# A change to a kernel

A Trainium2 kernel in raw Bass. Each change is traced through the code before it is run; then its result is given, and at the end why.

## The inputs

From the reference program:

~~~python
D_MODEL = 1024
BATCH = 1
SEQ = 2048
DEPTH = 1
D_MIX = D_MODEL
HG_HEADS = 4
HG_DK = 128
HG_DV = 128
HG_WIDTH = HG_HEADS * HG_DV
HG_CHUNK = 64
AT_HEADS = 8
AT_HEAD_DIM = 64
AT_WIDTH = AT_HEADS * AT_HEAD_DIM
DILATED_PATTERNS = ((128, 1), (512, 4), (2048, 16))
ATT_BLOCK = 128
ROPE_THETA = 10000.0
NORM_EPS = 1e-6
IN_SPLITS = (HG_HEADS * HG_DK, HG_HEADS * HG_DK, HG_WIDTH, HG_WIDTH,
             AT_WIDTH, AT_WIDTH, AT_WIDTH, AT_WIDTH)
IN_COLS = sum(IN_SPLITS)
kernel_name = "hgrn2_dilated_attn_parallel_hybrid"
_drawn_inputs = setup_inputs
def setup_inputs(seed: int = 0) -> dict:
    key = jax.random.key(seed)
    ks = jax.random.split(key, 8)
    x = jax.random.normal(ks[0], (BATCH, SEQ, D_MODEL), jnp.float32)
    norm_w = 1.0 + 0.02 * jax.random.normal(ks[1], (DEPTH, D_MODEL), jnp.float32)
    w_in = jax.random.normal(ks[2], (DEPTH, D_MODEL, IN_COLS), jnp.float32) * D_MODEL ** -0.5
    hgrn_lb_logits = 0.5 * jax.random.normal(ks[3], (DEPTH + 1, HG_HEADS * HG_DK), jnp.float32)
    hg_norm_w = 1.0 + 0.02 * jax.random.normal(ks[4], (DEPTH, HG_HEADS * HG_DV), jnp.float32)
    w_out = jax.random.normal(ks[5], (DEPTH, D_MIX, D_MODEL), jnp.float32) * D_MIX ** -0.5
    final_norm_w = 1.0 + 0.02 * jax.random.normal(ks[6], (D_MODEL,), jnp.float32)
    return {"x": x, "norm_w": norm_w, "w_in": w_in, "hgrn_lb_logits": hgrn_lb_logits,
            "hg_norm_w": hg_norm_w, "w_out": w_out, "final_norm_w": final_norm_w}
def setup_inputs(seed=0):
    import zlib
    import numpy as np
    out = dict(_drawn_inputs(seed))
    spreads = {}
    factors = {'norm_w': 4.613, 'hgrn_lb_logits': 2.71, 'hg_norm_w': 7.514, 'final_norm_w': 2.738}
    for name, (base, spread) in spreads.items():
        noise = np.random.default_rng([zlib.crc32(name.encode()), seed]).standard_normal(out[name].shape)
        drawn = base * np.exp(spread * noise) if base else spread * noise
        out[name] = __import__('jax').numpy.asarray(drawn.astype(out[name].dtype))
    for name, factor in factors.items():
        out[name] = (out[name] * factor).astype(out[name].dtype)
    return out
~~~

## The kernel

This version passes the check below. Parts that the changes do not touch are left out, as marked.

~~~python
import itertools
from contextlib import ExitStack
import numpy as np
import concourse.bass as bass
from concourse import mybir
F32 = mybir.dt.float32
F32R = mybir.dt.float32r
I32 = mybir.dt.int32
ALU = mybir.AluOpType
ACT = mybir.ActivationFunctionType
P = 128
SEQ, D = 2048, 1024
# ... lines 13 to 16 left out
AT_BLOCKS = AT_UNITS * 4
AT_TILES = AT_UNITS * 16
# ... lines 19 to 23 left out
NEAR_SLOTS = 3
FAR_SLOTS = 6
# ... lines 26 to 33 left out
BT = SEQ // BLOCKS
CH = BT // P
# ... lines 36 to 52 left out
        tiles = [("T", u, tile + i) for i in range(HG_TILES[u][b])]
# ... lines 54 to 77 left out
def steps_before(kind, step):
    return sum(k == kind for k, _, _ in HG_STEPS[:HG_STEPS.index(step)])
# ... lines 80 to 95 left out
def far_runs(tile):
    runs, kk, many = [], 0, tile // CH % BLOCKS + 1
    while kk < many:
        run = min(many - kk, FAR_SLOTS - far_slot(tile, kk) % FAR_SLOTS)
        runs.append((kk, run))
        kk += run
# ... lines 102 to 104 left out
def build(nc, x, w_groups, w_units, w_out, norm_w, gate_g, lb_logits, final_w, rope, near_mask, far_mask, tri_masks, out):
# ... lines 106 to 109 left out
    wt_dram = nc.dram_tensor("mix_weights", (AT_BLOCKS, 2, 2, BT), F32, kind="Internal").ap()
    stat_dram = nc.dram_tensor("far_stats", (AT_BLOCKS, BT * 4), F32, kind="Internal").ap()
    with ExitStack() as ctx:
# ... lines 113 to 115 left out
        def sem(name):
            return ctx.enter_context(nc.semaphore(name))
        bank = [ctx.enter_context(nc.psum_tensor(f"bank{i}", [P, 512], F32)) for i in range(8)]
        U_HI, U_LO, W_AT, STAGE, IDENT, SG, VG, ROOM_AT, NW = 0, 16384, 32768, 40960, 41984, 42112, 42368, 42880, 57040
# ... lines 120 to 126 left out
        ident = at("ident", IDENT, [P])
# ... lines 128 to 134 left out
            def take(self, *shape):
                n = int(np.prod(shape))
                a = room[:, self.at:self.at + n]
                self.at += n
                assert self.at <= ROOM, self.at
                if len(shape) == 2:
                    a = a.rearrange("p (a b) -> p a b", a=shape[0])
                elif len(shape) == 3:
                    a = a.rearrange("p (a b c) -> p a b c", a=shape[0], b=shape[1])
                return a
# ... lines 145 to 152 left out
        qb, kb, fb, Ab, Rb, Vb = (r.take(BT) for _ in range(6))
        sgq, osq = r.take(BT), r.take(BT)
        base_k, base_q, lev8, lev16, lev32, lev64 = (r.take(BT) for _ in range(6))
# ... lines 156 to 158 left out
        states = [r.take(CH, P) for _ in range(2)]
        tot = {h: r.take(BT // h) for h in (8, 16, 32, 64, 128)}
        vg_blk = [r.take(CH, GC) for _ in range(2)]
# ... lines 162 to 164 left out
        xt = [p.take(D) for _ in range(2)]
        p2 = Room()
        p2.at = (3 * P + 2 * HG_UNITS + 2 + 3 * HG_UNITS + 16 + (HG_UNITS + 1) * P + P)
        xn = [p2.take(D) for _ in range(2)]
        xsq = p2.take(D)
        un = [p2.take(KT_N, P) for _ in range(2)]
        xt += [p2.take(D) for _ in range(2)]
# ... lines 172 to 179 left out
        def take(name, shape, dt=F32):
            where = spot[0]
            spot[0] += int(np.prod(shape))
            assert spot[0] <= NW, spot[0]
            return at(name, where, shape, dt), where
# ... lines 185 to 187 left out
        r1, _ = take("r1", [BT])
        t2, t2_at = take("t2", [BT])
        t3, _ = take("t3", [BT])
        turned = [at("turned0", t1_at, [2, BT], F32R), at("turned1", t2_at, [2, BT], F32R)]
        tab, tab_at = take("tab", [2, BT])
        wide = at("wide", tab_at, [2, BT])
        far_v, _ = take("far_v", [FAR_SLOTS, P])
        near_v, _ = take("near_v", [NEAR_SLOTS, P])
        p_far, _ = take("p_far", [2, BT])
        far_m, _ = take("far_m", [BT])
        gate, _ = take("gate", [BT])
        st_near = [take(f"st_near{s}", [CH, 4])[0] for s in range(2)]
# ... lines 200 to 206 stand in the diff
        wo_raw = [u_raw[:, :, 512 * s:512 * s + 512] for s in range(2)]
        strips = iter([U + SEQ * k + D + 512 * z for U in (U_HI, U_LO) for k in range(KT_N) for z in range(2)])
        def late(name, shape, dt=F32):
            where = [next(strips) for _ in range(int(np.prod(shape)) // 512)]
            assert where[-1] - where[0] < D
            return at(name, where[0], shape, dt)
        mT_hi = [late(f"mT_hi{s}", [KT_N, P], F32R) for s in range(2)]
        strip_of_lo = U_HI + SEQ * 2 + D
        mT_lo = [late(f"mT_lo{s}", [KT_N, P], F32R) for s in range(2)]
        xr = [late(f"xr{s}", [D]) for s in range(MX_SLOTS)]
# ... lines 217 to 232 left out
        for i, name in enumerate(("S3", "S4")):
            rows = slice(4 * i, 4 * i + 4)
            parts[name] = (mT_hi[0][:, rows, :], mT_lo[0][:, rows, :], mT_raw[:, rows, :])
# ... lines 236 to 248 left out
        def weights_step(n):
            return 2 if n == AT_BLOCKS - 1 else 1
# ... lines 251 to 271 left out
        lb_cur = sem("lb_cur")
        rs_half, dve_step, pool_step = sem("rs_half"), sem("dve_step"), sem("pool_step")
        a_ready, b_ready, z_ready = sem("a_ready"), sem("b_ready"), sem("z_ready")
        a_read, b_read, th_done = sem("a_read"), sem("b_read"), sem("th_done")
        z_done, roped, qk_hi = sem("z_done"), sem("roped"), sem("qk_hi")
        qk_lo, tab_landed = sem("qk_lo"), sem("tab_landed")
        ks_landed = [sem(f"ks_landed{h}") for h in range(2)]
        qd_landed = [sem(f"qd_landed{h}") for h in range(2)]
        mask_landed, s_ready, s_taken = sem("mask_landed"), sem("s_ready"), sem("s_taken")
        e_done, pt_mm, pt_near_far1 = sem("e_done"), sem("pt_mm"), sem("pt_near_far1")
        pt_far0, pv_mm, o_read = sem("pt_far0"), sem("pv_mm"), sem("o_read")
# ... lines 283 to 289 stand in the diff
        wo_landed = [sem(f"wo_landed{s}") for s in range(8)]
        wo_hi_done, wo_lo_pool, wo_lo_dve = sem("wo_hi_done"), sem("wo_lo_pool"), sem("wo_lo_dve")
        fw_landed, mT_mm, mhi_done = sem("fw_landed"), sem("mT_mm"), sem("mhi_done")
        mlo_done, y_ready, hsum_done = sem("mlo_done"), sem("y_ready"), sem("hsum_done")
        hsq_done, frs_done, fin_done = sem("hsq_done"), sem("frs_done"), sem("fin_done")
        fin_stored = [sem("fin_stored0"), sem("fin_stored1")]
        t_landed, t_made = [sem(f"t_landed{i}") for i in range(4)], sem("t_made")
        t_hi_done, t_lo_done = sem("t_hi_done"), sem("t_lo_done")
        part_hi, part_lo, sum_made, diff_made = sem("part_hi"), sem("part_lo"), sem("sum_made"), sem("diff_made")
        product_done, taken, p5_kept = sem("product_done"), sem("taken"), sem("p5_kept")
        xr_landed = [sem(f"xr_landed{i}") for i in range(MX_SLOTS)]
# ... lines 301 to 313 left out
        def dst_of(piece):
# ... lines 315 to 323 left out
            rows = slice(4 * half, 4 * half + 4)
            if kind == 2:
                return z_hi[:, rows, :], z_lo[:, rows, :], st_
            cols = slice(P * kind, P * kind + P)
            return w_hi[1][:, rows, cols], w_lo[1][:, rows, cols], st_
# ... lines 329 to 348 left out
        def _(sp):
            def after(semaphore, value):
                sp.wait_ge(semaphore, value)
                if not isinstance(value, int):
                    sp.sem_inc(passed_sp, 1)
            def load_piece(n, i):
                if not (isinstance(n, int) and 4 * n + i < 2):
                    after(lo_done, n * 4 + (i - 1))
                sp.dma_start(stage[i % 2][:, :, :],
                             w_groups[bass.ds(n, 1), :, 2 * i:2 * i + 2, :].rearrange("a p k c -> (a p) k c"))\
                    .then_inc(w_landed[i % 2], 16)
            def phase1_store(U, t, values=False):
                if values:
                    after(sig_done, U * 16 + (t + 1))
                    sp.dma_start(v_dram[U - HG_UNITS, t * P:(t + 1) * P, :], vg_tile[t % 2][:, :]).then_inc(vg_stored[t % 2], 16)
                    return
                after(gated, U * 16 + (t + 1))
                sp.dma_start(vg_dram[bass.ds(U, 1), t * P:(t + 1) * P, :].rearrange("a t c -> (a t) c"),
                             vg_tile[t % 2][:, :]).then_inc(vg_stored[t % 2], 16)
            for counted in (q_read, f_read, kt_read, st_ready, out_done0, out_done1, lev_ready, kt_mm,
                            u_mm, osq_done, rs_done, fk_ready, o_mm, out_stored0, out_stored1):
                sp.sem_inc(counted, ONE)
            sp.dma_start(nw[:, :], norm_w).then_inc(const_ready, 16)
            def load_x(t):
                sp.dma_start(xt[t % X_SLOTS], x[t * P:(t + 1) * P, :]).then_inc(x_landed[t % X_SLOTS], 16)
# ... lines 374 to 377 left out
            for i in (2, 3):
                sp.dma_start(first_raw(i), w_groups[0, :, 2 * i:2 * i + 2, :]).then_inc(w_first[i - 2], 16)
            load_x(2)
            load_x(3)
            sp.dma_start(lb_in, lb_logits).then_inc(lb_landed, 16)
            sp.dma_start(g_all, gate_g).then_inc(g_landed, 16)
            sp.dma_start(tri, tri_masks).then_inc(tri_landed, 16)
# ... lines 385 to 392 left out
            def load_vg(u, b):
# ... lines 394 to 396 left out
                sp.dma_start(vg_blk[b % 2], vg_dram[u, b * BT:(b + 1) * BT, :].rearrange("(c t) n -> t c n", c=CH))\
                    .then_inc(vg_loaded[b % 2], 16)
            for kind, u, i in HG_STEPS:
# ... lines 400 to 406 left out
                elif kind == "Z":
                    after((out_done0, out_done1)[i % 2], u * 2 + (i // 2 + 1 + ONE))
                    dst = mixed_dram[i * BT:(i + 1) * BT, u * P:(u + 1) * P]
                    sp.dma_start(dst.rearrange("(c t) n -> t c n", c=CH), vg_blk[i % 2][:, :, P:GC])\
# ... lines 411 to 419 left out
            def load_mixed(t):
                sp.dma_start(mx[t % MX_SLOTS][:, :], mixed_dram[t * P:(t + 1) * P, :]).then_inc(mx_landed[t % MX_SLOTS], 16)
            def load_residual(t):
                sp.dma_start(xr[t % MX_SLOTS][:, :], x[t * P:(t + 1) * P, :]).then_inc(xr_landed[t % MX_SLOTS], 16)
            def load_attended(t):
                sp.dma_start(at_in[t % AT_SLOTS][:, :, :],
                             at_dram.rearrange("(k p) s -> p k s", k=4)[:, :, t * P:(t + 1) * P]).then_inc(at_landed[t % AT_SLOTS], 16)
            def store_output(n):
                v, b = divmod(n, BLOCKS)
                sp.dma_start(at_dram[v * P:(v + 1) * P, b * BT:(b + 1) * BT], wide[:, 0, :]).then_inc(comb_stored, 16)
            def load_table(n):
                sp.dma_start(tab[:, :, :], rope[n % BLOCKS]).then_inc(tab_landed, 16)
            def load_unit_piece(piece):
                v, rest = (0, 4 + piece - HG_PIECES) if piece < HG_PIECES + 2 else divmod(piece - HG_PIECES + 4, 6)
                after(lo_done, piece - 1)
                sp.dma_start(stage[piece % 2][:, :, :].rearrange("p a b -> p (a b)"), w_units[v, rest]).then_inc(w_landed[piece % 2], 16)
            def load_near(T):
                v, t = divmod(T, TILES)
                src = v_dram[v // 2, t * P:(t + 1) * P, (v % 2) * P:(v % 2 + 1) * P]
                sp.dma_start(near_v[:, T % NEAR_SLOTS, :], src.rearrange("(m c) n -> c m n", c=CH))\
                    .then_inc(nv_landed[T % NEAR_SLOTS], 16)
            def load_far(T):
                v, t = divmod(T, TILES)
                for kk, many in far_runs(T):
                    z = far_slot(T, kk) % FAR_SLOTS
                    src = v_dram[v // 2, kk * BT:(kk + many) * BT, (v % 2) * P:(v % 2 + 1) * P]
                    sp.dma_start(far_v[:, z:z + many, :], src.rearrange("(k m c) n -> c m k n", c=CH, m=P)[T % CH])\
                        .then_inc(fv_landed[T % 2], 16)
            def gather_queries(n, h):
                for z in range(2):
                    src = turned[z][32 * h:32 * h + 32, :, :].bitcast(F32).rearrange("p a b -> p (a b)")
                    sp.dma_start(qd[(2 * n + h) % Q_SLOTS][64 * z:64 * z + 64, :, :].bitcast(F32).rearrange("p a b -> p (a b)"),
# ... lines 452 to 457 left out
            sp.dma_start(near_m[:, :], near_mask).then_inc(mask_landed, 16)
            sp.dma_start(far_m[:, :], far_mask).then_inc(mask_landed, 16)
            load_unit_piece(HG_PIECES)
            load_unit_piece(HG_PIECES + 1)
            for t in range(TILES):
# ... lines 463 to 465 left out
                if t in (5, 6):
                    gather_keys(sp, 0, (t - 5,))
# ... lines 468 to 471 left out
            for z in range(2):
                after(vg_stored[z], (DENSE + 1) * 128)
            load_near(0)
            load_near(1)
            load_far(0)
            def load_far_stats(n):
                after(stat_stored, 16 * (n + 1))
                if n >= 2:
                    after(wts_ready, n - 1)
                sp.dma_start(st_farn[n % 2][:, :, :],
# ... lines 482 to 491 stand in the diff
            for T in range(AT_TILES):
                n, i = divmod(T, CH)
                v, g = divmod(n, BLOCKS)
                if i == 0 and n >= 1:
                    load_far_stats(n - 1)
                if i == 0 and g >= 1 and v + 1 < AT_UNITS:
                    load_unit_piece(unit_pieces(v + 1)[2 * g - 2])
                    load_unit_piece(unit_pieces(v + 1)[2 * g - 1])
                if i == weights_step(n) and n >= 1:
                    store_weights(n - 1)
                    widen_weights(n - 1)
                if i == 2 and n + 1 < AT_BLOCKS:
# ... lines 504 to 507 left out
                    if g != 3:
                        gather_keys(sp, n + 1, (1,))
                if i == 3 and n + 1 < AT_BLOCKS:
                    after(s_ready, 3 * T + 2)
                    gather_queries(n + 1, 1)
                    if g == 3:
                        after(s_ready, 3 * T + 3)
                        gather_keys(sp, n + 1, (1,))
                if i == 3 and n + 2 < AT_BLOCKS:
                    after(b_read, n + 2)
                    if n >= 1:
                        after(comb_stored, 16 * n)
# ... lines 520 to 534 left out
                if i == weights_step(n) + 1 and n >= 1:
                    after(comb_done, n)
                    store_output(n - 1)
                if i == 3:
                    after(e_done, 4 * T + 4)
                    sp.dma_start(stat_dram[n].rearrange("(i w) -> i w", i=P),
                                 st_far[n % 2][:, :, :].rearrange("p a b -> p (a b)")).then_inc(stat_stored, 16)
                if T == AT_TILES - 5:
                    after(z_ready, AT_BLOCKS)
                    after(comb_stored, 16 * (AT_BLOCKS - 3))
# ... lines 545 to 547 left out
                if T == AT_TILES - 2:
                    sp.dma_start(fw[:, :], final_w).then_inc(fw_landed, 16)
# ... lines 550 to 554 left out
            def store(t):
                after(fin_done, t + 1)
                sp.dma_start(out[t * P:(t + 1) * P, :], sum_of(t)[:, :]).then_inc(fin_stored[t % 2], 16)
# ... lines 558 to 583 left out
            for p in range(2, PAIRS):
# ... lines 585 to 588 left out
                after(comb_stored, 16 * (AT_BLOCKS - 3 + first // CH))
# ... lines 590 to 604 left out
        def _(pe):
            def split_matmuls(dst, lhs_hi, lhs_lo, rhs_hi, rhs_lo, done, pieces=None):
                for k in range(KT_N):
                    if pieces is not None and k % 2 == 0:
                        pe.wait_ge(lo_done, pieces + k // 2 + 1)
# ... lines 610 to 615 left out
            def run(matmuls):
                for _ in matmuls:
                    pass
# ... lines 619 to 632 left out
            def x_transposes(t):
# ... lines 634 to 636 left out
                for k in range(KT_N):
                    last = nc.tensor.transpose(bank[1 + 2 * (t % 2) + k // 4][:, (k % 4) * P:(k % 4 + 1) * P],
                                               xn[t % 2][:, k * P:(k + 1) * P], ident[:, :])
                last.then_inc(xT_done, 1)
            def idle_transposes(many):
                for _ in range(many):
                    nc.tensor.transpose(bank[5][:, 0:P], ident[:, :], ident[:, :])
# ... lines 644 to 647 left out
            for t in range(TILES):
# ... lines 649 to 652 left out
                if t == 0:
                    run(itertools.islice(matmuls, 16))
                    x_transposes(2)
                run(matmuls)
# ... lines 657 to 671 left out
            def scan_block(u, b, beside):
                pe.wait_ge(lev_ready, u * 4 + (b + 1 + ONE))
                pe.wait_ge(kt_read, u * 4 + (b + ONE))
                for c in range(CH):
                    last = nc.tensor.transpose(bank[4][:, c * P:(c + 1) * P], kb[:, c * P:(c + 1) * P], ident[:, :])
                last.then_inc(kt_mm, 1)
                pe.wait_ge(lev_read, u * (4 * LEVELS) + (b * LEVELS + 2))
                for l, (ka, qa) in enumerate(level_ops):
                    for c in range(CH):
                        later = qa[:, c * P:(c + 1) * P].rearrange("p (n s h) -> p n s h", s=2, h=4 << l)[:, :, 1, :] if 0 < l < COMPACT else None
                        for z in range(1 if l >= COMPACT else 2):
                            keys = slice(c * P + 64 * z, c * P + 64 * z + 64)
                            if l == 0:
                                rows, cols, queries_ = z, level_cols(0, c), qa[:, keys]
                            elif l < COMPACT:
                                rows, cols, queries_ = z, level_cols(l, c), later
                            else:
                                rows, cols, queries_ = c % 2, level_cols(l, c // 2), qa[:, c * P + 64:(c + 1) * P]
                            last = nc.tensor.matmul(level_bank(l)[64 * rows:64 * rows + 64, cols], ka[:, keys], queries_, start=True, stop=True)
                    last.then_inc(lev_mm, 1)
                run(itertools.islice(beside, 9))
# ... lines 693 to 700 left out
                run(beside)
# ... lines 702 to 714 left out
            for at_, (kind, u, b) in enumerate(HG_STEPS):
                if kind == "P":
                    if (kind, u, b) not in started:
                        run(queries(u, b))
                    run(forgets(u, b))
# ... lines 720 to 728 left out
                elif kind == "T" and (kind, u, b) not in started:
                    run(value_tile(u, b))
# ... lines 731 to 764 left out
            def filler(kind, n, part):
                for _ in filler_matmuls(kind, n, part):
# ... lines 767 to 790 left out
            def between(T, first, many):
                if T <= AT_TILES - 4:
                    return itertools.chain.from_iterable(filler_matmuls(*f) for f in fillers(T, first, many))
                at_ = 6 * (T - (AT_TILES - 3)) + first - 2
                return itertools.chain.from_iterable(output_matmuls(*f) for f in out_fill[max(at_, 0):at_ + many])
            def mixed_transposes(t):
# ... lines 797 to 805 left out
                for k in range(4):
                    last = nc.tensor.transpose(turn_bank(t)[:, k * P:(k + 1) * P], mx[t % MX_SLOTS][:, k * P:(k + 1) * P], ident[:, :])
# ... lines 808 to 813 left out
            for t in range(TILES):
                run(phase1_tile(DENSE + 1, t, "dense"))
# ... lines 816 to 825 left out
            def scores(T, beside):
# ... lines 827 to 848 left out
                if j == 0:
                    if g == 0 and n >= 1:
                        run(itertools.islice(beside, 5))
                    near_scores(0)
                    far_scores(0)
                    run(itertools.islice(beside, 2))
                    near_scores(1).then_inc(s_ready, 1)
                    far_scores(1)
                else:
                    near_scores(0)
                    near_scores(1).then_inc(s_ready, 1)
                    far_scores(0)
# ... lines 861 to 868 stand in the diff
                pe.wait_ge(e_done, 4 * T + 2)
                pe.wait_ge(pt_near_far1, 2 * T)
                for h in range(2):
                    for kk in range(lo, 2):
                        last = nc.tensor.transpose(bank[4][:, (2 * h + kk) * P:(2 * h + kk + 1) * P],
                                                   p_near[:, h, kk * P:(kk + 1) * P], ident[:, :])
# ... lines 875 to 882 stand in the diff
            def turn_far1(T):
                g = T // CH % BLOCKS
                pe.wait_ge(e_done, 4 * T + 4)
                pe.wait_ge(pt_near_far1, 2 * T + 1)
                for kk in range(g + 1):
                    last = nc.tensor.transpose(bank[4][:, kk * P:(kk + 1) * P], p_far[:, 1, kk * P:(kk + 1) * P], ident[:, :])
                last.then_inc(pt_mm, 1)
            def weigh(T):
                g = T // CH % BLOCKS
                lo = 1 if T % TILES == 0 else 0
                near_o, far_o = 2 * P * (T % 2), 2 * P * (T % 2) + P
# ... lines 894 to 898 left out
                                         start=(kk == lo), stop=(kk == 1))
                pe.wait_ge(pt_far0, T + 1)
                pe.wait_ge(pt_near_far1, 2 * T + 2)
                for kk in range(g + 1):
                    for h in range(2):
                        hs = slice(HD * h, HD * h + HD)
                        last = nc.tensor.matmul(bank[6][hs, far_o:far_o + P], far_v[:, far_slot(T, kk) % FAR_SLOTS, hs], pT[1 + h][:, kk, :],
                                                start=(kk == 0), stop=(kk == g))
                last.then_inc(pv_mm, 1)
            def values_landed(T):
                for s in range(T - 1 if T % TILES else T, T + 1):
# ... lines 910 to 932 stand in the diff
                    run(itertools.islice(pieces, 1))
                    pe.wait_ge(fv_landed[(T - 1) % 2], 16 * far_loads(T - 1))
                    run(itertools.islice(pieces, 1))
                    if T + 1 < AT_TILES:
                        pe.wait_ge(s_taken, 4 * T + 2)
                    run(pieces)
                    weigh(T - 1)
# ... lines 940 to 952 stand in the diff
            weigh(AT_TILES - 1)
            def pair_transposes(p):
                first = PLAIN + 2 * p
                for t in (first, first + 1):
                    pe.wait_ge(mx_landed[t % MX_SLOTS], 16 * (t // MX_SLOTS + 1))
                if p == 0:
                    pe.wait_ge(mlo_done, PLAIN)
                else:
                    pe.wait_ge(part_lo, BLOCKS_OF_PAIR * (p - 1) + 1)
                    pe.wait_ge(sum_made, 2 * p)
                for t in (first, first + 1):
                    for k in range(4):
                        last = nc.tensor.transpose(turn_bank(t)[:, k * P:(k + 1) * P], mx[t % MX_SLOTS][:, k * P:(k + 1) * P], ident[:, :])
                last.then_inc(mT_mm, 2)
            def product(bk, name, w_of, start):
                a_hi, a_lo, _ = parts[name]
# ... lines 969 to 972 left out
                    last = nc.tensor.matmul(bk[:, :], a_lo[:, k, :], b_hi[:, k, :], start=False, stop=(k == 3), skip_group_check=not start)
                last.then_inc(product_done, 1)
            def quarter(k_half, n_half):
                rows = slice(4 * k_half, 4 * k_half + 4)
                return wo_hi[n_half][:, rows, :], wo_lo[n_half][:, rows, :]
            def pair_products(p):
                bx, by, bz = pair_banks(p)
                t1_, t2_, t3_, t4_ = ((t_hi[i], t_lo[i]) for i in range(4))
                mine = BLOCKS_OF_PAIR * p
                if p == 0:
# ... lines 983 to 989 stand in the diff
                product(bx, "A11", quarter(0, 0), True)
                if p + 1 < PAIRS:
                    pair_transposes(p + 1)
                pe.wait_ge(part_lo, mine + 2)
                pe.wait_ge(t_lo_done, 1)
                product(bz, "S1", t1_, True)
                pe.wait_ge(part_lo, mine + 5)
                pe.wait_ge(t_lo_done, 2)
                pe.wait_ge(taken, PRODUCTS * p + 1)
                product(bx, "S2", t2_, False)
# ... lines 1000 to 1002 left out
                product(bx, "S3", t3_, False)
                pe.wait_ge(part_lo, mine + 6)
                pe.wait_ge(p5_kept, p + 1)
                product(bz, "S4", quarter(1, 1), False)
                pe.wait_ge(part_lo, mine + 7)
                pe.wait_ge(t_lo_done, 4)
                pe.wait_ge(taken, PRODUCTS * p + 4)
                product(bx, "A22", t4_, False)
            for t in range(1, PLAIN):
                if t + 1 < PLAIN:
# ... lines 1013 to 1019 stand in the diff
            for p in range(PAIRS):
                pair_products(p)
        @block.scalar
        def _(act):
            def split_hi(n, i, slot):
                if not (isinstance(n, int) and n == 0):
                    act.wait_ge(w_landed[i % 2], n * 32 + 16 * (i // 2))
                elif i < 2:
                    act.wait_ge(w_landed[i], 16)
                else:
# ... lines 1030 to 1032 left out
            def split_unit_hi(piece):
                hi, _, raw = dst_of(piece)
# ... lines 1035 to 1147 left out
            def exp_differences(n):
                act.wait_ge(diff_done, n + 1)
                nc.scalar.activation(ea[:, :, :], ea[:, :, :], ACT.Exp)
                nc.scalar.activation(eb[:, :, :], eb[:, :, :], ACT.Exp).then_inc(exp_comb, 1)
            def load_out_weights(j):
                act.wait_ge(z_ready, AT_BLOCKS - 3 + j // 4)
                rows = slice(2 * (j % 4), 2 * (j % 4) + 2)
                nc.scalar.dma_start(wo_raw[j // 4][:, rows, :], w_out[j // 4, :, rows, :]).then_inc(wo_landed[j], 16)
# ... lines 1156 to 1158 left out
            def out_weights_hi(j):
                act.wait_ge(wo_landed[j], 16)
                rows = slice(2 * (j % 4), 2 * (j % 4) + 2)
                nc.scalar.copy(wo_hi[j // 4][:, rows, :], wo_raw[j // 4][:, rows, :]).then_inc(wo_hi_done, 1)
# ... lines 1163 to 1169 left out
            for T in range(AT_TILES + 1):
# ... lines 1171 to 1186 left out
                if 1 <= n < AT_BLOCKS and i == weights_step(n) - 1:
# ... lines 1188 to 1285 left out
        def _(pool):
# ... lines 1287 to 1305 left out
            nc.gpsimd.memset(ident[:, :], 0.0).then_inc(pool_step, 1)
            nc.gpsimd.memset(half_neg, -0.5).then_inc(pool_step, 1)
            pool.wait_ge(pool_step, 2)
            nc.gpsimd.affine_select(out=ident[:, :], in_=ident[:, :], compare_op=ALU.not_equal, fill=1.0,
# ... lines 1310 to 1365 left out
            def keys_first(n, pieces):
                pool.wait_ge(lo_done, pieces)
# ... lines 1368 to 1371 left out
                if n >= 2:
                    pool.wait_ge(wts_ready, n - 1)
# ... lines 1374 to 1382 left out
            def combine(n):
                pool.wait_ge(wide_landed, 32 * (n + 1))
                pool.wait_ge(o_read, 4 * (n + 1))
                nc.gpsimd.tensor_tensor(wide[:, 0, :], wide[:, 0, :], o_nf[:, 0, :], ALU.mult).then_inc(weighed, 1)
                far = wide[:, 1, :].rearrange("p (m c) -> p m c", c=CH)
                nc.gpsimd.tensor_tensor(far, far, o_nf[:, 1, :].rearrange("p (c m) -> p m c", c=CH), ALU.mult).then_inc(weighed, 1)
                pool.wait_ge(weighed, 2 * n + 2)
                nc.gpsimd.tensor_tensor(wide[:, 0, :], wide[:, 0, :], wide[:, 1, :], ALU.add).then_inc(comb_added, 1)
                pool.wait_ge(z_done, n + 1)
                pool.wait_ge(comb_added, n + 1)
                nc.gpsimd.tensor_tensor(wide[:, 0, :], wide[:, 0, :], gate_of(n), ALU.mult).then_inc(comb_done, 1)
# ... lines 1394 to 1398 left out
            def out_weights_lo(j):
                pool.wait_ge(wo_hi_done, j + 1)
                rows = slice(2 * (j % 4), 2 * (j % 4) + 2)
                nc.gpsimd.tensor_tensor(wo_lo[j // 4][:, rows, :], wo_raw[j // 4][:, rows, :], wo_hi[j // 4][:, rows, :].bitcast(F32),
# ... lines 1403 to 1411 left out
            for T in range(AT_TILES + 1):
# ... lines 1413 to 1425 left out
                if i == weights_step(n) and n >= 1:
# ... lines 1427 to 1466 left out
        def _(dve):
# ... lines 1468 to 1711 left out
                        src, msk, dst = bank[2 + h][:, 0:P * (g + 1)], far_m[:, BT - P * (g + 1):], p_far[:, h, 0:P * (g + 1)]
                    else:
                        src, msk, dst = bank[1][:, h * 2 * P + lo:(h + 1) * 2 * P], near_m[:, lo:], p_near[:, h, lo:]
                    stt = (st_far if far else st_near)[n % 2]
                    nc.vector.tensor_tensor_reduce(out=dst, in0=src, in1=msk, scale=1.0, scalar=3e38, op0=ALU.add, op1=ALU.min,
                                                   accum_out=stt[:, j, h:h + 1]).then_inc(s_taken, 1)
            def take_far0(T):
                g = T // CH % BLOCKS
                dve.wait_ge(pt_mm, 3 * T + 2)
                dve.wait_ge(pv_mm, T)
                nc.vector.tensor_copy(pT[1][:, 0:g + 1, :].rearrange("p a b -> p (a b)"), bank[5][:, 0:P * (g + 1)]).then_inc(pt_far0, 1)
# ... lines 1723 to 1730 stand in the diff
                tick(tt(ea[:, :, :], top[:, :, :], near[:, :, 0:2], ALU.subtract))
                tt(eb[:, :, :], top[:, :, :], far[:, :, 0:2], ALU.subtract).then_inc(diff_done, 1)
            def mix_weights(n):
                near, far = st_near[n % 2], st_farn[n % 2]
                dve.wait_ge(exp_comb, n + 1)
                tick(tt(den[:, :, :], ea[:, :, :], near[:, :, 2:4]))
                tick(tt(tsum[:, :, :], eb[:, :, :], far[:, :, 2:4]))
                settle()
                tick(tt(den[:, :, :], den[:, :, :], tsum[:, :, :], ALU.add))
                settle()
                tick(nc.vector.reciprocal(den[:, :, :], den[:, :, :]))
                settle()
                for f, w in enumerate((ea, eb)):
# ... lines 1744 to 1754 stand in the diff
                tt(wo_lo[j // 4][:, rows, :], wo_raw[j // 4][:, rows, :], wo_hi[j // 4][:, rows, :].bitcast(F32), ALU.subtract)\
                    .then_inc(wo_lo_dve, 1)
            def mixed_lo(t):
                dve.wait_ge(mhi_done, t + 1)
                tt(mT_lo[t % 2][:, 4:8, :], at_in[t % AT_SLOTS][:, :, :], mT_hi[t % 2][:, 4:8, :].bitcast(F32), ALU.subtract)
                tt(mT_lo[t % 2][:, 0:4, :].rearrange("p a b -> p (a b)"), turn_bank(t)[:, :],
                   mT_hi[t % 2][:, 0:4, :].rearrange("p a b -> p (a b)").bitcast(F32), ALU.subtract).then_inc(mlo_done, 1)
            def residual(z, q):
                dve.wait_ge(y_ready, 2 * z + q + 1)
# ... lines 1764 to 1769 stand in the diff
            queries_keys_lo(0)
            dve.wait_ge(mask_landed, 32)
            dve.wait_ge(vz_ready, (DENSE + 2) * 16)
            for T in range(AT_TILES):
                n, i = divmod(T, CH)
                v, g = divmod(n, BLOCKS)
                if i == 0:
# ... lines 1777 to 1784 stand in the diff
                    mixed_lo(1)
                if i == 2 and n + 1 < AT_BLOCKS:
                    queries_keys_lo(n + 1)
                if T == AT_TILES - 3:
                    mixed_lo(0)
                if i == (1 if n == AT_BLOCKS - 1 else 3):
                    dve.wait_ge(th_done, n + 1)
                    nc.vector.scalar_tensor_tensor(out=gate_of(n), in0=gate_of(n), scalar=1.0, in1=bank[filler_bank("Z", n)][:, :],
                                                   op0=ALU.add, op1=ALU.mult).then_inc(z_done, 1)
                if i == 0 and n >= 2:
                    dve.wait_ge(stat_stored, 16 * (n - 1))
                lows(T, 0)
                if T >= 1:
                    take_far0(T - 1)
                lows(T, 1)
                if i == weights_step(n) - 1 and n >= 1:
                    differences(n - 1)
                if i == 0 and n + 1 < AT_BLOCKS:
# ... lines 1803 to 1808 stand in the diff
                    out_weights_lo(j)
            take_far0(AT_TILES - 1)
            residual(0, 1)
            def finished(z):
                dve.wait_ge(frs_done, z + 1)
                if z == 0:
                    dve.wait_ge(fw_landed, 16)
                h = sum_of(z)
                nc.vector.scalar_tensor_tensor(out=h[:, :], in0=h[:, :], scalar=rs_f[:, z:z + 1], in1=fw[:, :],
                                               op0=ALU.mult, op1=ALU.mult).then_inc(fin_done, 1)
            def combination_lo(i, order):
# ... lines 1820 to 1849 left out
            def take(p, row, half, add, product, order):
                t = PLAIN + 2 * p + row
                dve.wait_ge(product_done, PRODUCTS * p + product)
                if order in (1, 2, 4, 7):
                    dve.wait_ge(xr_landed[t % MX_SLOTS], 16 * (t // MX_SLOTS + 1))
                else:
                    dve.wait_ge(taken, PRODUCTS * p + {3: 1, 5: 4, 6: 2}[order])
                cols = xr[t % MX_SLOTS][:, 512 * half:512 * half + 512]
                tt(cols, add, cols, ALU.add).then_inc(taken, 1)
            def prepared_first(p):
                if p < PAIRS:
                    half_lo(p, "A11")
                    first_sum(p)
            mixed_lo(2)
            for q in range(2):
                residual(1, q)
            differences(AT_BLOCKS - 1)
# ... lines 1867 to 1872 stand in the diff
            combination_lo(0, 1)
            residual(3, 0)
            half_lo(0, "A11")
            first_sum(0)
            second_sum(0)
            half_lo(0, "S1")
            half_lo(0, "A12")
            finished(2)
            residual(3, 1)
# ... lines 1882 to 1888 stand in the diff
                take(p, 0, 0, bx, 1, 1)
                half_lo(p, "A22")
                for z in ((PLAIN - 1,) if p == 0 else (PLAIN + 2 * p - 2, PLAIN + 2 * p - 1)):
                    finished(z)
                if p == 0:
                    combination_lo(2, 2)
                else:
                    prepared_first(p + 1)
                take(p, 0, 1, bx, 3, 2)
                if p == 0:
                    combination_lo(3, 4)
# ... lines 1900 to 1978 left out
~~~

## The check

Each version is built for the chip and then run in the instruction-level simulator with its race detector on. The run must end, and the outputs must be finite and agree with the reference within bounds. A version can fail by a data race, a semaphore race, a deadlock, NaN or inf, wrong values, a read of memory that it has not written, or a refusal by the build. The simulator fills memory that was never written with NaN and refuses most reads of bytes that still belong to an earlier tile. The race detector takes semaphore waits and drains, with what follows from them, as order. Queue order serves between TensorE's matmuls and transposes, except in the row-tile case below; on another engine it does not order a compute instruction's write after an earlier compute instruction's read, whatever the distance. It also counts as data races, when nothing orders them, two engines on one PSUM bank and 32-partition quadrant, reads included; two matmuls from different row tiles of one tiling mode into one bank and quadrant; and two Pool instructions in which different Q7 cores both read or both write the same 16 partitions, the cores being counted from each operand's start partition. A wait on an engine's compute instruction covers its earlier compute instructions. Most reads of SBUF or PSUM bytes last written under another tensor's name are refused, padding included.

## Change 1, to the kernel above

~~~diff
--- before.py
+++ after.py
@@ -200,7 +200,9 @@
         st_far = [take(f"st_far{s}", [CH, 4])[0] for s in range(2)]
         st_farn = [take(f"st_farn{s}", [CH, 4])[0] for s in range(2)]
         top, ea, eb, den, tsum = (take(s, [CH, 2])[0] for s in ("top", "ea", "eb", "den", "tsum"))
-        w16, _ = take("w16", [2, 2, CH])
+        w32, _ = take("w32", [32])
+        w16 = w32[:, 0:16].rearrange("p (f h c) -> p f h c", f=2, h=2)
+        w_rows, _ = take("w_rows", [32])
         u_raw = at("u_raw", U_LO, [KT_N, SEQ])
         wo_hi = [u_hi[:, :, 512 * s:512 * s + 512] for s in range(2)]
         wo_lo = [u_lo[:, :, 512 * s:512 * s + 512] for s in range(2)]
@@ -283,7 +285,7 @@
         nv_landed = [sem(f"nv_landed{s}") for s in range(NEAR_SLOTS)]
         fv_landed = [sem(f"fv_landed{s}") for s in range(2)]
         stat_stored, stat_landed, diff_done = sem("stat_stored"), sem("stat_landed"), sem("diff_done")
-        exp_comb, wts_ready, wt_mm = sem("exp_comb"), sem("wts_ready"), sem("wt_mm")
+        exp_comb, wts_ready = sem("exp_comb"), sem("wts_ready")
         wt_read, comb_added, comb_done = sem("wt_read"), sem("comb_added"), sem("comb_done")
         comb_stored, wt_stored, wide_landed = sem("comb_stored"), sem("wt_stored"), sem("wide_landed")
         weighed, sin_done, k_first, k_second = sem("weighed"), sem("sin_done"), sem("k_first"), sem("k_second")
@@ -482,10 +484,14 @@
                              stat_dram[n].rearrange("(c t w) -> t c w", c=CH, w=4)).then_inc(stat_landed, 16)
             def store_weights(n):
                 after(wt_read, n + 1)
-                sp.dma_start(wt_dram[n].rearrange("f h (c t) -> (f h c) t", c=CH), wide[0:16, 1, 0:P]).then_inc(wt_stored, 16)
+                rows = wt_dram[n].rearrange("f h (c t) -> (f h c) t", c=CH)
+                for k in range(4):
+                    sp.dma_start(rows[:, 32 * k:32 * k + 32], w_rows[32 * k:32 * k + 16, :]).then_inc(wt_stored, 16)
             def widen_weights(n):
-                after(wt_stored, 16 * (n + 1))
+                after(wt_stored, 64 * (n + 1))
                 after(b_read, min(n + 3, AT_BLOCKS))
+                if n >= 1:
+                    after(comb_stored, 16 * n)
                 for h in range(2):
                     sp.dma_start(wide[HD * h:HD * h + HD, :, :], wt_dram[n, :, h, :][None, :, :].to_broadcast([HD, 2, BT]))\
                         .then_inc(wide_landed, 16)
@@ -861,8 +867,6 @@
                     far_scores(1)
                 for _ in beside:
                     pass
-                if j == weights_step(n) and n >= 1:
-                    turn_weights(n - 1)
             def turn_near_far0(T):
                 g = T // CH % BLOCKS
                 lo = 1 if T % TILES == 0 else 0
@@ -875,8 +879,6 @@
                 last.then_inc(pt_mm, 1)
                 pe.wait_ge(e_done, 4 * T + 3)
                 pe.wait_ge(pt_far0, T)
-                if T >= CH:
-                    pe.wait_ge(wt_read, (T - weights_step(T // CH) + 1) // CH)
                 for kk in range(g + 1):
                     last = nc.tensor.transpose(bank[5][:, kk * P:(kk + 1) * P], p_far[:, 0, kk * P:(kk + 1) * P], ident[:, :])
                 last.then_inc(pt_mm, 1)
@@ -910,23 +912,16 @@
                     pe.wait_ge(nv_landed[s % NEAR_SLOTS], 16 * (s // NEAR_SLOTS + 1))
             def outputs_read(T):
                 pe.wait_ge(o_read, T - 1 if T % CH == 1 else T)
-            def turn_weights(n):
-                pe.wait_ge(wts_ready, n + 1)
-                pe.wait_ge(pt_far0, min(4 * (n + 1) + weights_step(n + 1) - 1, AT_TILES))
-                nc.tensor.matmul(bank[5][0:16, 0:P], w16[:, :, :, :].rearrange("p f h c -> p (f h c)"), ident[:, :],
-                                 start=True, stop=True).then_inc(wt_mm, 1)
             for T in range(AT_TILES):
                 scores(T, between(T, 0, 2))
-                if T >= 1:
-                    turn_near_far0(T - 1)
-                run(between(T, 2, 2))
+                run(between(T, 2, 1))
                 if T >= 1:
                     turn_far1(T - 1)
                 if T == AT_TILES - 3:
                     mixed_transposes(1)
-                pieces = between(T, 4, 2)
+                pieces = between(T, 3, 3)
                 if T >= 1:
-                    run(itertools.islice(pieces, 2))
+                    run(itertools.islice(pieces, 5))
                     values_landed(T - 1)
                     run(itertools.islice(pieces, 1))
                     outputs_read(T - 1)
@@ -940,13 +935,12 @@
                 else:
                     run(pieces)
                     pe.wait_ge(s_taken, 2)
+                turn_near_far0(T)
                 if T == AT_TILES - 4:
                     mixed_transposes(0)
-            run(between(AT_TILES, 0, 2))
-            turn_near_far0(AT_TILES - 1)
-            run(between(AT_TILES, 2, 2))
+            run(between(AT_TILES, 0, 3))
             turn_far1(AT_TILES - 1)
-            run(between(AT_TILES, 4, 4))
+            run(between(AT_TILES, 3, 5))
             values_landed(AT_TILES - 1)
             outputs_read(AT_TILES - 1)
             pe.wait_ge(fv_landed[(AT_TILES - 1) % 2], 16 * far_loads(AT_TILES - 1))
@@ -983,7 +977,7 @@
                     pe.wait_ge(hsum_done, 2 * PLAIN - 2)
                 elif p == 1:
                     pe.wait_ge(hsum_done, 2 * PLAIN)
-                    pe.wait_ge(wt_read, AT_BLOCKS)
+                    pe.wait_ge(pt_far0, AT_TILES)
                 else:
                     pe.wait_ge(taken, PRODUCTS * (p - 1))
                 pe.wait_ge(part_lo, mine + 1)
@@ -1013,7 +1007,6 @@
                     mixed_transposes(t + 1)
                 for half in range(1 if t == 1 else 0, 2):
                     if t == PLAIN - 1 and half == 1:
-                        turn_weights(AT_BLOCKS - 1)
                         pair_transposes(0)
                     for k in range(KT_N):
                         run(output_matmuls(t, half, k))
@@ -1723,8 +1716,6 @@
             def differences(n):
                 near, far = st_near[n % 2], st_farn[n % 2]
                 dve.wait_ge(stat_landed, 16 * (n + 1))
-                if n >= 1:
-                    dve.wait_ge(wt_mm, n)
                 settle()
                 tick(tt(top[:, :, :], near[:, :, 0:2], far[:, :, 0:2], ALU.min))
                 settle()
@@ -1744,11 +1735,11 @@
                     last = nc.vector.scalar_tensor_tensor(out=w16[:, f, :, :].rearrange("p h c -> p c h"), in0=w[:, :, :], scalar=0.5,
                                                           in1=den[:, :, :], op0=ALU.mult, op1=ALU.mult)
                 last.then_inc(wts_ready, 1)
-            def take_weights(n):
-                dve.wait_ge(wt_mm, n + 1)
+            def turn_weights(n):
+                dve.wait_ge(wts_ready, n + 1)
                 if n >= 1:
-                    dve.wait_ge(comb_stored, 16 * n)
-                nc.vector.tensor_copy(wide[0:16, 1, 0:P], bank[5][0:16, 0:P]).then_inc(wt_read, 1)
+                    dve.wait_ge(wt_stored, 64 * n)
+                nc.vector.transpose(w_rows[:, :], w32[:, :]).then_inc(wt_read, 1)
             def out_weights_lo(j):
                 dve.wait_ge(wo_hi_done, j + 1)
                 rows = slice(2 * (j % 4), 2 * (j % 4) + 2)
@@ -1764,6 +1755,7 @@
                 dve.wait_ge(xr_landed[z % MX_SLOTS], 16 * (z // MX_SLOTS + 1))
                 cols = slice(512 * q, 512 * q + 512)
                 tt(sum_of(z)[:, cols], y_bank(z, q)[:, :], xr[z % MX_SLOTS][:, cols], ALU.add).then_inc(hsum_done, 1)
+            nc.vector.memset(w32[:, :], 0.0)
             rope_a(0)
             rope_first(0)
             rope_second(0)
@@ -1777,8 +1769,6 @@
                     restart()
                 if i == 0 and n + 1 < AT_BLOCKS:
                     rope_a(n + 1)
-                if i == weights_step(n) and n >= 1:
-                    take_weights(n - 1)
                 if i == 1 and n + 1 < AT_BLOCKS:
                     rope_second(n + 1)
                 if T == AT_TILES - 2:
@@ -1803,6 +1793,7 @@
                     rope_first(n + 1)
                 if i == weights_step(n) - 1 and n >= 1:
                     mix_weights(n - 1)
+                    turn_weights(n - 1)
                 if T == AT_TILES - 2:
                     residual(0, 0)
                 for j in {AT_TILES - 9: (1,), AT_TILES - 6: (3,), AT_TILES - 5: (5,), AT_TILES - 3: (7,)}.get(T, ()):
@@ -1867,6 +1858,7 @@
             finished(0)
             mixed_lo(3)
             mix_weights(AT_BLOCKS - 1)
+            turn_weights(AT_BLOCKS - 1)
             residual(2, 0)
             finished(1)
             residual(2, 1)
@@ -1882,7 +1874,6 @@
             combination_lo(1, 3)
             for name in ("S3", "S2", "S4"):
                 half_lo(0, name)
-            take_weights(AT_BLOCKS - 1)
             for p in range(PAIRS):
                 more = p + 1 < PAIRS
                 bx, by, bz = (bk[:, :] for bk in pair_banks(p))
~~~

### Trace

**Step 1. The hunks in order.**
- `w16` [2,2,CH] becomes a view of columns 0:16 of a new `w32` [32]; a new `w_rows` [32] follows. SBUF grows by 48 floats a partition.
- Semaphore `wt_mm` is gone.
- SP `store_weights`: four DMAs from `w_rows`, 64 on `wt_stored` a block. `widen_weights` waits for 64(n+1) and, new, `comb_stored` 16n.
- PE: `turn_weights` and its two calls are removed; the `wt_read` wait before bank 5 is removed.
- PE loop: `turn_near_far0(T)` moves from after `scores(T+1)` to the end of trip T; filler slices become (0,2),(2,1),(3,3), and after the loop (0,3),(3,5).
- PE pair 1 waits `pt_far0` AT_TILES instead of `wt_read`.
- DVE: `differences` loses its `wt_mm` wait; `take_weights` becomes `turn_weights`, a Vector transpose; a memset of `w32`; calls moved behind `mix_weights`.

**Step 2. Does the transpose give the right bytes?** The Trainium skill's VectorE page says that this engine transposes independent 32×32 blocks, SBUF to SBUF. `w32` is [128,32], four blocks down the partitions. So `w_rows[32k+j, t] = w32[32k+t, j]`. Column j is (f,h,c), from `rearrange("p (f h c) -> p f h c", f=2, h=2)` with c=4. The store sends `w_rows[32k:32k+16, :]` to `rows[:, 32k:32k+32]`, where rows are `(f h c)`. For k=3, row 5 is f=0,h=1,c=1, tokens 96..127. That is what the old matmul with the identity gave. Shapes are [16,32] on both sides, and all 128 tokens are covered.

**Step 3. Are all bytes of `w32` written before the transpose?** Columns 0:16 come from both trips of the `scalar_tensor_tensor` loop, and 16:32 from `nc.vector.memset(w32[:, :], 0.0)`. Both are under the name `w32`. The transpose waits `wts_ready, n + 1`, incremented by the last STT; that covers the first STT and the memset. Rows 16..31 of each block of `w_rows` are written and never read.

**Step 4. May the next `mix_weights` write `w32` while the previous transpose reads it?** Queue order on DVE does not order that write after the read. For n=1: the transpose of n=0 is issued, then `differences(1)` ticks `top`, calls `settle()`, and later `mix_weights(1)` waits `exp_comb, 2`. That exponential waits `diff_done, 2`, an increment of a DVE instruction after the transpose. A wait covers earlier instructions, so the read is finished. The same chain covers `den` and `tsum`.

The lost `wt_mm` wait also stood before the writes of `top`, `ea`, `eb`. The new `dve.wait_ge(wts_ready, n + 1)` in `turn_weights` already finishes every read of `mix_weights(n)` before DVE goes on. That line closes the removed wait.

**Step 5. `w_rows` against its stores.** Before transpose n, DVE waits `wt_stored, 64 * n`: blocks 0..n-1, four stores each, all sixteen increments of each. For n=15 the value is 960, and the store of block 14 is issued at T=62 (`weights_step(15)=2`). SP waits `wt_read, n + 1` before storing. Stores of block n cannot start before DVE passed 64n, so no foreign increment fills the count. On SP, 64(n+1) needs all four.

**Step 6. `wide`.** `take_weights` used to wait `comb_stored` before touching `wide`; does the widening still have that order? `if n >= 1: after(comb_stored, 16 * n)` supplies it: outputs 0..n-1 are stored. In the loop, `widen_weights(n-1)` at i=1 (i=2 for n=15) needs output n-2, issued at i=2 of the previous block, so SP does not wait for its own later DMA. Block 15 needs 240: output 14, issued at T=63; the tail call is among left-out lines, which follow the loop. `tab`, in the same bytes, is still guarded by `after(b_read, min(n + 3, AT_BLOCKS))`. The DRAM read follows `wt_stored`.

**Step 7. Bank 5.** Its writers in this part are now the p_far transposes alone, ordered by `pe.wait_ge(pt_far0, T)` against `take_far0(T-1)`. With the weights gone from the bank, the removed `wt_read` wait has nothing left to guard. For pair 1, `pt_far0, AT_TILES` is the last read. For `pair_transposes(0)`, `mlo_done, PLAIN` comes from `mixed_lo(3)`, issued after `take_far0(AT_TILES - 1)`, which covers that read should the bank be shared.

**Step 8. Does the moved `turn_near_far0` deadlock?** T=0: waits e_done 2, pt_near_far1 0, e_done 3, pt_far0 0. DVE runs `lows(0,0)`, `lows(0,1)` with no take between; these need only `scores(0)`.

T=5: PE has run scores(5), turn_far1(4), weigh(4), then waits e_done 22, pt_near_far1 10, e_done 23, pt_far0 5. DVE runs lows(5,0), `take_far0(4)` (pt_mm 14, which turn_near_far0(4) gave in trip 4; pv_mm 4, weigh(3) in trip 4), then lows(5,1). All needed PE work is already issued. `pt_near_far1` 10 needs turn_far1(4), earlier in the trip.

T=63: e_done 255 needs lows(63,1) after take_far0(62), pt_mm 188, given at the end of trip 62. After the loop, turn_far1(63) waits 256, and DVE's take_far0(63) needs pt_mm 191 and pv_mm 63: both issued.

The remaining question is whether ACT, before its third exponential of T, waits for a filler from `between(T+1, 0, 2)`, which now comes later. DVE before lows(T,0) could not, since PE already waited `s_taken, 4 * T + 2` in trip T. ACT's loop is left out, so this is not settled by a printed line.

**Step 9. pT overwritten early?** `turn_near_far0(T)` still follows `weigh(T-1)` on PE, so waiting for its pt_mm still implies the old reads of `pT`; only `scores(T+1)` and its fillers changed sides. `turn_far1(T)` waits `pt_near_far1, 2 * T + 1` before bank 4 is rewritten. Bank 4 and 5 are now first written in trip 0; e_done 2 stands behind DVE and ACT work that follows the earlier phases.

**Step 10. Fillers.** For T=61, `out_fill` slices are 0:1 and 1:4, then at T=62 4:6; previously 0:2, 2:4, 4:6. After the loop 16:19, 19:24 against 16:18, 18:20, 20:24. Nothing is lost or doubled. `fillers` itself is left out; the index ranges 0..5 agree. `islice(pieces, 5)` only moves waits.

**Step 11. The early memset.** `w32` lies in the `take` area, and earlier phases use the room. The memset precedes `rope_a(0)` without a wait of its own, whereas `w16` was first written about four tiles later. Which older buffer lies there depends on left-out allocations; `vg_blk`, still read by SP's last store, would be the bad neighbour. The printed tensors place `w32` near the end of the area, and `vg_tile` seems to lie at VG, outside it. No printed line shows an overlap. The total against `NW` cannot be formed.

**Step 12. Weighing.** Data layout, semaphore counts, reuse of `w32`, `w_rows`, `wide` and bank 5 all close on printed lines. The open points are the unguarded early memset, the ACT order and 192 bytes of room. The riskiest new access is the transpose's write of `w_rows` beside the four stores, closed by `dve.wait_ge(wt_stored, 64 * n)`. The forecast is a pass, with a data race at the memset as the likeliest alternative.

Verdict before the run: it passes the check (chance of passing: 70 in 100).

### Result

The version passed the check. It also gave the right result on a Trainium2 chip.

## Why change 1 passed

A near version deadlocked:

~~~text
DeadlockException: Deadlock detected!
simulate(): machine quiescent with 20 timeline(s) still parked — deadlock:
  Core 0: DVE waits for PE, PE waits for DVE.
  Core 0: DVE is stuck at I-16472 (TensorCopy, kernel.py:1748): wt_mm (Sem189) is 0 and must be >= 1. PE I-6123 (Matmult, kernel.py:916) would add 1, but PE is stuck at it; 15 more instructions would add to it.
  Core 0: PE is stuck at I-6123 (Matmult, kernel.py:916): pt_far0 (Sem176) is 4 and must be >= 5. DVE I-16486 (TensorCopy, kernel.py:1719) would add 1, but comes 11 instructions after I-16472, where DV
~~~

From that version to this one (the hunks that bear on the fault; 8 others are left out):

~~~diff
--- before.py
+++ after.py
@@ -483,8 +485,12 @@
             def store_weights(n):
                 after(wt_read, n + 1)
-                sp.dma_start(wt_dram[n].rearrange("f h (c t) -> (f h c) t", c=CH), wide[0:16, 1, 0:P]).then_inc(wt_stored, 16)
+                rows = wt_dram[n].rearrange("f h (c t) -> (f h c) t", c=CH)
+                for k in range(4):
+                    sp.dma_start(rows[:, 32 * k:32 * k + 32], w_rows[32 * k:32 * k + 16, :]).then_inc(wt_stored, 16)
             def widen_weights(n):
-                after(wt_stored, 16 * (n + 1))
+                after(wt_stored, 64 * (n + 1))
                 after(b_read, min(n + 3, AT_BLOCKS))
+                if n >= 1:
+                    after(comb_stored, 16 * n)
                 for h in range(2):
                     sp.dma_start(wide[HD * h:HD * h + HD, :, :], wt_dram[n, :, h, :][None, :, :].to_broadcast([HD, 2, BT]))\
@@ -862,6 +868,4 @@
                 for _ in beside:
                     pass
-                if j == weights_step(n) and n >= 1:
-                    turn_weights(n - 1)
             def turn_near_far0(T):
                 g = T // CH % BLOCKS
@@ -876,6 +880,4 @@
                 pe.wait_ge(e_done, 4 * T + 3)
                 pe.wait_ge(pt_far0, T)
-                if T > CH:
-                    pe.wait_ge(wt_read, (T - weights_step(T // CH)) // CH)
                 for kk in range(g + 1):
                     last = nc.tensor.transpose(bank[5][:, kk * P:(kk + 1) * P], p_far[:, 0, kk * P:(kk + 1) * P], ident[:, :])
@@ -911,9 +913,4 @@
             def outputs_read(T):
                 pe.wait_ge(o_read, T - 1 if T % CH == 1 else T)
-            def turn_weights(n):
-                pe.wait_ge(wts_ready, n + 1)
-                pe.wait_ge(pt_far0, min(4 * (n + 1) + weights_step(n + 1), AT_TILES))
-                nc.tensor.matmul(bank[5][0:16, 0:P], w16[:, :, :, :].rearrange("p f h c -> p (f h c)"), ident[:, :],
-                                 start=True, stop=True).then_inc(wt_mm, 1)
             for T in range(AT_TILES):
                 scores(T, between(T, 0, 2))
@@ -1742,9 +1736,9 @@
                                                           in1=den[:, :, :], op0=ALU.mult, op1=ALU.mult)
                 last.then_inc(wts_ready, 1)
-            def take_weights(n):
-                dve.wait_ge(wt_mm, n + 1)
+            def turn_weights(n):
+                dve.wait_ge(wts_ready, n + 1)
                 if n >= 1:
-                    dve.wait_ge(comb_stored, 16 * n)
-                nc.vector.tensor_copy(wide[0:16, 1, 0:P], bank[5][0:16, 0:P]).then_inc(wt_read, 1)
+                    dve.wait_ge(wt_stored, 64 * n)
+                nc.vector.transpose(w_rows[:, :], w32[:, :]).then_inc(wt_read, 1)
             def out_weights_lo(j):
                 dve.wait_ge(wo_hi_done, j + 1)
@@ -1775,6 +1770,4 @@
                 if i == 0 and n + 1 < AT_BLOCKS:
                     rope_a(n + 1)
-                if i == weights_step(n) and n >= 1:
-                    take_weights(n - 1)
                 if i == 1 and n + 1 < AT_BLOCKS:
                     rope_second(n + 1)
@@ -1801,4 +1794,5 @@
                 if i == weights_step(n) - 1 and n >= 1:
                     mix_weights(n - 1)
+                    turn_weights(n - 1)
                 if T == AT_TILES - 2:
                     residual(0, 0)
~~~

The risky move is `turn_near_far0(T)`, now issued at the end of trip T, one tile ahead. It fills bank 5 early. Likely for that reason, the near version made its weights matmul, which wrote `bank[5][0:16, 0:P]`, wait for one more read: `min(4 * (n + 1) + weights_step(n + 1), AT_TILES)`. For n=0 that is 4 + 1 = 5, where the kernel before the change has 4.

The fifth `pt_far0` comes from `take_far0(4)`, which DVE issues in trip T=5. But in that trip DVE first runs `take_weights(0)`, at `i == weights_step(n)`, and waits there for `wt_mm`. The message shows this pair: the TensorCopy needs `wt_mm` 1 and has 0; the Matmult needs `pt_far0` 5 and has 4, and its increment comes 11 instructions after the stuck copy. The rule comes from the code and the message: DVE's later increment cannot run while an earlier instruction on it waits.

Here `nc.vector.transpose(w_rows[:, :], w32[:, :])` takes the weights off PE and bank 5. It stands behind `mix_weights(n - 1)` on DVE itself and waits for `wts_ready` and the earlier stores only. The Trainium skill's VectorE page gives 32×32 blocks, SBUF to SBUF, and the four stores of 16 rows match that. With `w_rows` as source, `wide` is guarded by the new `after(comb_stored, 16 * n)`.

The trace in hindsight. The pass was reached by sound reasons: steps 2, 5, 6 and 7, and step 8, which traced the moved transposes at T=0, 5 and 63. Step 7's "nothing left to guard" in bank 5 is the heart of it, though the cycle through `take_weights` was not named.

Step 8 is false at the last trip: "PE already waited `s_taken, 4 * T + 2` in trip T" is skipped for T=63 by `if T + 1 < AT_TILES`.
Step 9 is false at T=60: "only `scores(T+1)` and its fillers changed sides"; `mixed_transposes(0)` did too.

The simulator run settles the ACT order and the early memset, and the build the room, left open in steps 8, 11 and 12; these rested on left-out lines. The right result on the chip is reported separately.

To carry over. When PE work that fills a shared PSUM bank is issued a tile earlier, recount the waits of the bank's other user, and check that the engine expected to free the bank is not already waiting for that user.
